# A change to a kernel

A Trainium2 kernel in Tile for eight cores. Each change is traced through the code before it is run; then its result is given, and at the end why.

## The inputs

From the reference program:

~~~python
D_MODEL = 1024
BATCH = 1
SEQ = 4096
DEPTH = 1
CHUNK = 64
N_MIXERS = 2
N_POOL_LAYERS = (DEPTH + N_MIXERS - 1) // N_MIXERS
N_GLA_LAYERS = DEPTH // N_MIXERS
POOL_WIDTH = D_MODEL
POOL_WINDOWS = (2, 4, 8, 16)
POOL_GROUPS = len(POOL_WINDOWS)
POOL_GROUP_DIM = POOL_WIDTH // POOL_GROUPS
GLA_HEADS = 4
GLA_KEY_WIDTH = D_MODEL // 2
GLA_VALUE_WIDTH = D_MODEL
GLA_HEAD_K = GLA_KEY_WIDTH // GLA_HEADS
GLA_HEAD_V = GLA_VALUE_WIDTH // GLA_HEADS
GLA_GATE_RANK = 16
GLA_GATE_NORMALIZER = 16.0
GLA_IN_WIDTH = 2 * GLA_KEY_WIDTH + 2 * GLA_VALUE_WIDTH + GLA_GATE_RANK
RMS_EPS = 1e-6
kernel_name = "hybrid_pool_gla_streaming_trunk"
_drawn_inputs = setup_float32
def setup_float32(seed: int = 0) -> dict:
    key = jax.random.key(0)
    ks = jax.random.split(key, 16)
    nrm = jax.random.normal
    f32 = jnp.float32
    NP, NG = N_POOL_LAYERS, N_GLA_LAYERS
    return {
        "x": nrm(ks[0], (BATCH, SEQ, D_MODEL), f32),
        "norm_w": 1.0 + 0.02 * nrm(ks[1], (DEPTH, D_MODEL), f32),
        "pool_in_w": nrm(ks[2], (NP, D_MODEL, 2 * POOL_WIDTH), f32) * D_MODEL ** -0.5,
        "pool_group_w": nrm(ks[3], (NP, POOL_GROUPS, POOL_GROUP_DIM, POOL_GROUP_DIM), f32) * POOL_GROUP_DIM ** -0.5,
        "pool_group_b": 0.02 * nrm(ks[4], (NP, POOL_GROUPS, POOL_GROUP_DIM), f32),
        "pool_scale": 1.0 + 0.1 * nrm(ks[5], (NP, POOL_WIDTH), f32),
        "pool_out_w": nrm(ks[6], (NP, POOL_WIDTH, D_MODEL), f32) * POOL_WIDTH ** -0.5,
        "gla_in_w": nrm(ks[7], (NG, D_MODEL, GLA_IN_WIDTH), f32) * D_MODEL ** -0.5,
        "gla_gk_w": nrm(ks[8], (NG, GLA_GATE_RANK, GLA_KEY_WIDTH), f32) * GLA_GATE_RANK ** -0.5,
        "gla_gk_b": 0.02 * nrm(ks[9], (NG, GLA_KEY_WIDTH), f32),
        "gla_head_norm_w": 1.0 + 0.02 * nrm(ks[10], (NG, GLA_HEAD_V), f32),
        "gla_out_w": nrm(ks[11], (NG, GLA_VALUE_WIDTH, D_MODEL), f32) * GLA_VALUE_WIDTH ** -0.5,
        "final_norm_w": 1.0 + 0.02 * nrm(ks[12], (D_MODEL,), f32),
    }
def setup_float32(seed=0):
    import zlib
    import numpy as np
    out = dict(_drawn_inputs(seed))
    spreads = {}
    factors = {'norm_w': 3.958, 'pool_group_b': 5.392, 'final_norm_w': 2.888}
    for name, (base, spread) in spreads.items():
        noise = np.random.default_rng([zlib.crc32(name.encode()), seed]).standard_normal(out[name].shape)
        drawn = base * np.exp(spread * noise) if base else spread * noise
        out[name] = __import__('jax').numpy.asarray(drawn.astype(out[name].dtype))
    for name, factor in factors.items():
        out[name] = (out[name] * factor).astype(out[name].dtype)
    return out
def setup_inputs():
    return {k: jnp.asarray(v).astype(jnp.bfloat16) for k, v in setup_float32(0).items()}
~~~

## The kernel

This version passes the check below.

~~~python
import numpy as np
import concourse.bass as bass
from concourse import masks, mybir
from concourse.libnrt import ArmIdentity
from concourse.replica_groups import get_dma_mask_from_physical
F32 = mybir.dt.float32
BF16 = mybir.dt.bfloat16
ACT = mybir.ActivationFunctionType
ALU = mybir.AluOpType
ENG = mybir.EngineType
WINDOWS = (2, 4, 8, 16)
EPS = 1e-6
HALO = 16
ROWS = 512
D = 1024
N_ARM = 128
LINKS = (0, 3, 1, 2)
ORDER = (6, 7, 4, 5, 2, 3, 0, 1)
def input_shard_spec():
    return {"x": (None, ("core_a", "core_b", "hbm"), None)}
def core_table():
    t = np.zeros((8, 130), np.float32)
    for c in range(8):
        t[c, 0] = 0.0 if c == 0 else 1.0
        for g, w in enumerate(WINDOWS):
            for s in range(16):
                t[c, 1 + g * 16 + s] = w / min(s + 1, w) if c == 0 else 1.0
    t[:, 65:129] = 1.0 - t[:, 1:65]
    t[:, 129] = t[:, 1] - 1.0
    return t
def mask_between(src, dst):
    return get_dma_mask_from_physical(src.rid * 8 + src.pnc, dst.rid * 8 + dst.pnc)
def kernel(tc, ins, outs):
    nc = tc.nc
    xr = ins["x"].rearrange("b (t p) d -> (b t) p d", p=128)
    dst = outs[0].rearrange("b (r t p) d -> t p (b r) d", t=4, p=128)
    in_rows = ins["pool_in_w"].rearrange("n d c -> (n d) c")
    in_w = ins["pool_in_w"].rearrange("n (k p) c -> p (n k) c", p=128)
    out_w = ins["pool_out_w"].rearrange("n (k p) c -> p (n k) c", p=128)
    g_w = ins["pool_group_w"].rearrange("n g (k p) c -> p (n g) k c", p=128)
    table = nc.inline_tensor(core_table(), name="core_table")
    where = {a.logical: a.pa for a in (ArmIdentity(k, n=N_ARM) for k in range(N_ARM))}
    with (
        tc.tile_pool(name="const", bufs=1) as cp,
        tc.tile_pool(name="work", bufs=2) as wp,
        tc.tile_pool(name="small", bufs=6) as sp,
        tc.psum_pool(name="pmm", bufs=8) as pmm,
        tc.manual_schedule(engines={ENG.PE, ENG.Activation, ENG.DVE, ENG.Pool, ENG.SP}),
    ):
        recv = cp.tile([128, 4, 7, D], BF16, name="recv")
        wf = cp.tile([128, 8, D], BF16, name="wf")
        xs = [cp.tile([128, D], BF16, name=f"x{t}") for t in range(4)]
        xh = cp.tile([HALO, D], BF16, name="xh")
        idb = cp.tile([128, 128], BF16, name="idb")
        zero = cp.tile([128, 512], BF16, name="zero")
        wg = cp.tile([128, 8, D], BF16, name="wg")
        wo = cp.tile([128, 8, D], BF16, name="wo")
        hal = wo[:HALO]
        ws = cp.tile([128, D], BF16, name="ws")
        mine = cp.tile([128, D], BF16, name="mine")
        gw = cp.tile([128, 4, 2, 256], BF16, name="gw")
        nwr = cp.tile([8, 128], BF16, name="nwr")
        gbr = cp.tile([16, 128], BF16, name="gbr")
        nw = cp.tile([128, 8], F32, name="nw")
        gbc = cp.tile([128, 16], F32, name="gbc")
        gb, sc = gbc[:, 0:8], gbc[:, 8:16]
        tab = cp.tile([128, 130], F32, name="tab")
        btab = cp.tile([128, 6, 16], F32, name="btab")
        srow = cp.tile([1, D], BF16, name="srow")
        gbs = cp.tile([128, 8], F32, name="gbs")
        fw = cp.tile([128, D], BF16, name="fw")
        fws = cp.tile([128, 512], BF16, name="fws")
        x3s = cp.tile([128, 2, 512], BF16, name="x3s")
        both = cp.tile([128, 64], F32, name="both")
        mhalf = cp.tile([128, 1], F32, name="mhalf")
        hT = cp.tile([128, 8, HALO + ROWS], BF16, name="hT")
        sg = cp.tile([128, 8, ROWS], BF16, name="sg")
        v = cp.tile([128, 8, 2 * HALO + ROWS], BF16, name="v")
        os_ = [cp.tile([128, D], BF16, name=f"o{t}") for t in range(4)]
        with tc.collective(
            replica_groups=[list(range(8))], shared_outs=[recv[:], wf[:], hal], sems=22
        ) as cc:
            nc.vector.memset(zero[:], 0.0)
            ones = sp.tile([1, 128], BF16, name="ones")
            warm = sp.tile([128, 1], BF16, name="warm")
            nc.sync.dma_start(out=xs[0][:], in_=xr[0])
            nc.scalar.dma_start(out=srow[:], in_=ins["pool_scale"][:])
            nc.scalar.activation(warm[:], zero[:, 0:1], ACT.Silu)
            nc.sync.dma_start(out=xs[1][:], in_=xr[1])
            nc.scalar.dma_start(out=nwr[:], in_=ins["norm_w"].rearrange("n (k p) -> (n k) p", p=128))
            nc.sync.dma_start(out=wg[:, :, 0:256], in_=in_w[:, :, D : D + 256])
            nc.sync.dma_start(out=xs[2][:], in_=xr[2])
            nc.sync.dma_start(out=xs[3][128 - HALO :, :], in_=xr[3, 128 - HALO :, :])
            pid = nc.sync.partition_id()
            nc.sync.dma_start(out=ws[:], in_=in_rows[bass.ds(pid * 128, 128), 0:D])
            nc.sync.dma_start(out=gw[:], in_=g_w)
            nc.sync.dma_start(out=wg[:, :, 256:512], in_=in_w[:, :, D + 256 : D + 512])
            nc.sync.dma_start(out=xs[3][: 128 - HALO, :], in_=xr[3, : 128 - HALO, :])
            for a in (512, 768):
                nc.sync.dma_start(out=wg[:, :, a : a + 256], in_=in_w[:, :, D + a : D + a + 256])
            nc.sync.dma_start(out=gbr[0:8, :], in_=ins["pool_group_b"].rearrange("n g (k p) -> (n g k) p", p=128))
            nc.sync.dma_start(out=gbr[8:16, :], in_=ins["pool_scale"].rearrange("n (k p) -> (n k) p", p=128))
            nc.sync.dma_start(out=tab[:], in_=table[bass.ds(pid, 1), :].to_broadcast([128, 130]))
            masks.make_identity(nc, idb[:])
            nc.gpsimd.memset(mhalf[:], -0.5)
            nc.gpsimd.tensor_tensor(both[:], idb[:, 0:64], idb[:, 64:128], ALU.add)
            ppid = nc.gpsimd.partition_id()
            nc.vector.memset(ones[:], 1.0)
            nc.vector.memset(v[:, :, 0 : 2 * HALO], 0.0)
            pw = pmm.tile([128, 512], F32, name="pm")
            def spin(n):
                for _ in range(n):
                    nc.tensor.matmul(pw[:], zero[:, 0:128], zero[:], start=True, stop=True)
            spin(8)
            pv = pmm.tile([128, 512], F32, name="pm")[:].bitcast(BF16).rearrange("p (k n) -> p k n", n=128)
            nc.tensor.transpose(pv[:, 0, 0:8], nwr[:], idb[:8, :8])
            spin(2)
            def divide_scale(banks):
                scb = wp.tile([128, D], F32, name="h")
                for g in range(4):
                    src = banks[g // 2][:, g % 2 * 256 : g % 2 * 256 + 256]
                    nc.scalar.activation(scb[:, g * 256 : (g + 1) * 256], src, ACT.Copy, scale=1.0 / WINDOWS[g])
                return scb
            def bias_table():
                pb = narrow()
                nc.tensor.transpose(pb[:, 0, 0:16], gbr[:], idb[:16, :16])
                nc.vector.tensor_copy(gbc[:], pb[:, 0, 0:16])
                nc.vector.tensor_tensor(gbs[:], gb, sc, ALU.mult)
                for m in range(2, 8):
                    nc.vector.tensor_scalar(
                        btab[:, m - 2], tab[:, 65 + m // 2 * 16 : 81 + m // 2 * 16], gbs[:, m : m + 1], None, ALU.mult
                    )
            def stats(src, n, split):
                ss = sp.tile([128, 2], F32, name="ss")
                ms = sp.tile([128, 1], F32, name="ms")
                junk = wp.tile([128, D], BF16, name="junk")
                if split:
                    junk2 = wp.tile([128, 512], BF16, name="junk2")
                    nc.scalar.activation(
                        junk[:n, 0:512], src[:n, 0:512], ACT.Square, scale=1.0 / 32.0, accum_out=ss[:n, 0:1]
                    )
                    nc.vector.scalar_tensor_tensor(
                        junk2[:n],
                        src[:n, 512:],
                        1.0 / 1024.0,
                        src[:n, 512:],
                        ALU.mult,
                        ALU.mult,
                        accum_out=ss[:n, 1:2],
                    )
                    nc.vector.scalar_tensor_tensor(ms[:n], ss[:n, 0:1], EPS, ss[:n, 1:2], ALU.add, ALU.add)
                else:
                    nc.scalar.activation(junk[:n], src[:n], ACT.Square, scale=1.0 / 32.0, accum_out=ss[:n, 0:1])
                    nc.vector.tensor_scalar(ms[:n], ss[:n, 0:1], EPS, None, ALU.add)
                rs = sp.tile([128, 1], F32, name="rs")
                nc.gpsimd.tensor_tensor(rs[:n], ms[:n], mhalf[:n], ALU.pow)
                return rs
            def normalize(src, rs, n, mask):
                xn = wp.tile([128, D], BF16, name="xn")
                if mask is None:
                    nc.vector.tensor_scalar(xn[:n], src[:n], rs[:n], None, ALU.mult)
                else:
                    nc.vector.tensor_scalar(xn[:n], src[:n], rs[:n], mask[:n], ALU.mult, ALU.mult)
                return xn
            def narrow():
                bank = pmm.tile([128, 512], F32, name="pm")
                return bank[:].bitcast(BF16).rearrange("p (k n) -> p k n", n=128)
            def turn(src, n, other=range(5, 8)):
                parts = (narrow(), narrow())
                for k in range(8):
                    nc.tensor.transpose(parts[k in other][:, k, :n], src[:n, k * 128 : (k + 1) * 128], idb[:n, :n])
                return parts
            def evacuate(pt, n, col, scalar=range(5, 8), vector=((0, 5),)):
                for k in scalar:
                    nc.scalar.activation(
                        hT[:, k, col : col + n], pt[k in scalar][:, k, :n], ACT.Copy, scale=nw[:, k : k + 1]
                    )
                for a, b in vector:
                    nc.vector.tensor_tensor(
                        hT[:, a:b, col : col + n],
                        pt[0][:, a:b, :n],
                        nw[:, a:b].unsqueeze(2).to_broadcast([128, b - a, n]),
                        ALU.mult,
                    )
            def gate(m, c0, n):
                pg = pmm.tile([128, 512], F32, name="pm")
                for k in range(8):
                    nc.tensor.matmul(
                        pg[:, :n],
                        wg[:, k, m * 128 : (m + 1) * 128],
                        hT[:, k, HALO + c0 : HALO + c0 + n],
                        start=k == 0,
                        stop=k == 7,
                    )
                nc.scalar.activation(sg[:, m, c0 : c0 + n], pg[:, :n], ACT.Silu)
            def fold_transpose():
                pt = turn(ws, 128, range(4, 8))
                wsT = wp.tile([128, 8, 128], BF16, name="wsT", bufs=1)
                nc.vector.tensor_copy(wsT[:, 0:4], pt[0][:, 0:4])
                nc.scalar.activation(wsT[:, 4:8], pt[1][:, 4:8], ACT.Copy)
                return wsT
            def fold_multiply(wsT, scb):
                for h in range(2):
                    pf = pmm.tile([128, 512], F32, name="pm")
                    for gg in range(2):
                        g = 2 * h + gg
                        for k in range(2):
                            nc.tensor.matmul(
                                pf[:, gg * 256 : (gg + 1) * 256],
                                wsT[:, 2 * g + k, :],
                                gw[:, g, k, :],
                                start=k == 0,
                                stop=k == 1,
                            )
                    cols = slice(h * 512, (h + 1) * 512)
                    nc.vector.tensor_tensor(mine[:, cols], pf[:], scb[:, cols], ALU.mult)
                inc = cc.remote_dma_broadcast_einops(wf[:], mine[:], remote_sem=cc.sems[1], repeat="R p f -> S p R f")
                cc.wait_inc(cc.sems[1], inc, acquire=[wf[:]])
            def give_halo():
                return cc.remote_dma_broadcast_einops(
                    hal, xs[3][128 - HALO :, :], remote_sem=cc.sems[0], repeat="R p f -> S p R f"
                )
            def take_halo():
                cc.wait_inc(cc.sems[0], halo_inc, acquire=[hal])
                nc.gpsimd.tensor_copy(xh[:].unsqueeze(1), hal[:, bass.ds((ppid + 7) % 8, 1), :])
            def load_rest():
                for a in (4, 0):
                    nc.scalar.dma_start(out=wo[:, a : a + 4, :], in_=out_w[:, a : a + 4, :])
                nc.scalar.dma_start(out=fw[:], in_=ins["final_norm_w"][:].unsqueeze(0).to_broadcast([128, D]))
                for i in range(2):
                    ps, cs = slice(64 * i, 64 * i + 64), slice(512 * i, 512 * i + 512)
                    nc.scalar.dma_start(out=x3s[ps], in_=xr[3, :, cs].rearrange("(s p) c -> p s c", s=2))
                    nc.scalar.dma_start(
                        out=fws[ps], in_=ins["final_norm_w"][cs].unsqueeze(0).to_broadcast([64, 512])
                    )
            sums, ys, zs, waiting, late = [], [], [], [], []
            def flush():
                while waiting:
                    waiting.pop(0)()
            def values(t, part, after=None):
                s0, s1 = t * 128, (t + 1) * 128
                b0 = 2 * HALO + s0
                if part == 0:
                    sums.append(wp.tile([128, 8, HALO + 128], F32, name="su"))
                    ys.append(wp.tile([128, 8, 128], BF16, name="y"))
                    zs.append(wp.tile([128, 8, 128], BF16, name="z"))
                su, y, z = sums[t], ys[t], zs[t]
                for p in range(2 * part, 2 * part + 2):
                    pair = ORDER[2 * p : 2 * p + 2]
                    g, w = pair[0] // 2, WINDOWS[pair[0] // 2]
                    ms = slice(pair[0], pair[1] + 1)
                    e0, e1 = (HALO - w if t == 0 else HALO + s0), HALO + s1
                    c0, c1 = HALO + e0, HALO + e1
                    for m in pair:
                        pv = pmm.tile([128, 512], F32, name="pm")
                        for k in range(8):
                            nc.tensor.matmul(
                                pv[:, : e1 - e0],
                                wf[:, k, m * 128 : (m + 1) * 128],
                                hT[:, k, e0:e1],
                                start=k == 0,
                                stop=k == 7,
                            )
                        nc.scalar.activation(v[:, m, c0:c1], pv[:, : e1 - e0], ACT.Copy)
                        if g:
                            nc.vector.tensor_tensor_scan(
                                su[:, m, HALO - (c1 - c0 - 128) :],
                                v[:, m, c0:c1],
                                v[:, m, c0 - w : c1 - w],
                                gbs[:, m : m + 1] if t == 0 else sums[t - 1][:, m, HALO + 127 : HALO + 128],
                                ALU.add,
                                ALU.subtract,
                            )
                        else:
                            nc.vector.scalar_tensor_tensor(
                                z[:, m, :],
                                v[:, m, b0 - 1 : c1 - 1],
                                gbs[:, m : m + 1],
                                v[:, m, b0:c1],
                                ALU.add,
                                ALU.subtract,
                            )
                        if waiting:
                            waiting.pop(0)()
                    def mix(g=g, w=w, ms=ms, c1=c1):
                        if t == 0 and g:
                            first = su[:, ms, HALO : 2 * HALO]
                            fix = tab[:, 1 + g * 16 : 17 + g * 16].unsqueeze(1).to_broadcast([128, 2, 16])
                            nc.vector.tensor_tensor(first, first, fix, ALU.mult)
                            nc.vector.tensor_tensor(first, first, btab[:, ms.start - 2 : ms.stop - 2], ALU.add)
                        elif t == 0:
                            nc.vector.scalar_tensor_tensor(
                                z[:, ms, 0:1], v[:, ms, b0 : b0 + 1], tab[:, 129:130], z[:, ms, 0:1], ALU.mult, ALU.add
                            )
                        if g:
                            nc.vector.scalar_tensor_tensor(
                                z[:, ms, :], v[:, ms, b0:c1], -float(w), su[:, ms, HALO:], ALU.mult, ALU.add
                            )
                    def product(ms=ms):
                        nc.vector.tensor_tensor(y[:, ms, :], z[:, ms, :], sg[:, ms, s0:s1], ALU.mult)
                    waiting.append(mix)
                    (waiting if t < 3 else late).append(product)
                    if after is not None:
                        after[p - 2 * part]()
            state = {}
            def project(t):
                po = [pmm.tile([128, 512], F32, name="pm") for _ in range(2)]
                h = wp.tile([128, D], F32, name="h")
                hf = wp.tile([128, D], BF16, name="xn")
                for part in (range(6), range(6, 8)):
                    for q in range(2):
                        qs = slice(q * 512, (q + 1) * 512)
                        for i in part:
                            k = ORDER[i]
                            nc.tensor.matmul(po[q][:], ys[t][:, k, :], wo[:, k, qs], start=i == 0, stop=i == 7)
                for q in range(2):
                    qs = slice(q * 512, (q + 1) * 512)
                    nc.vector.tensor_tensor(h[:, qs], po[q][:], xs[t][:, qs], ALU.add)
                    nc.gpsimd.tensor_tensor(hf[:, qs], h[:, qs], fw[:, qs], ALU.mult)
                state[t] = h, hf
            def project_last():
                class Part:
                    pass
                def begin(half):
                    a = Part()
                    a.half, a.h, a.hf = half, wp.tile([128, 512], F32, name="h"), wp.tile([128, 512], BF16, name="xn")
                    a.ss = sp.tile([128, 2], F32, name="ss")
                    a.junk = wp.tile([128, 512], BF16, name="junk")
                    return a
                def multiply(a, cs, x_too, meanwhile=None):
                    a.po = pmm.tile([128, 512], F32, name="pm")
                    rows = slice(64 * a.half, 64 * a.half + 64)
                    n = cs.stop - cs.start
                    steps = [(idb[:, rows], xs[3])] * x_too + [(ys[3][:, k, rows], wo[:, k]) for k in ORDER]
                    for i, (lhsT, rhs) in enumerate(steps):
                        for q in range(2):
                            nc.tensor.matmul(
                                a.po[64 * q : 64 * q + 64, :n],
                                lhsT,
                                rhs[:, q * 512 + cs.start : q * 512 + cs.stop],
                                start=i == 0,
                                stop=i == len(steps) - 1,
                            )
                        if i == 3 and meanwhile is not None:
                            meanwhile()
                def absorb(a, cs, i, x_too):
                    src = a.po[:, : cs.stop - cs.start]
                    if not x_too:
                        nc.vector.tensor_tensor(a.h[:, cs], src, x3s[:, a.half, cs], ALU.add)
                        src = a.h[:, cs]
                    nc.scalar.activation(a.junk[:, cs], src, ACT.Square, scale=1.0 / 32.0, accum_out=a.ss[:, i : i + 1])
                    return lambda: nc.vector.tensor_tensor(a.hf[:, cs], src, fws[:, cs], ALU.mult)
                def reduce(a, count, after=None):
                    total = pmm.tile([128, 512], F32, name="pm")
                    for q in range(2):
                        for i in range(count):
                            nc.tensor.matmul(
                                total[64 * q : 64 * q + 64, 0:1],
                                both[:],
                                a.ss[:, i : i + 1],
                                start=i == 0,
                                stop=i == count - 1,
                            )
                    ms = sp.tile([128, 1], F32, name="ms")
                    rs = sp.tile([128, 1], F32, name="rs")
                    nc.vector.tensor_scalar(ms[:], total[:, 0:1], EPS, None, ALU.add)
                    nc.gpsimd.tensor_tensor(rs[:], ms[:], mhalf[:], ALU.pow)
                    if after is not None:
                        after()
                    o = os_[3][:, a.half * 512 : a.half * 512 + 512]
                    nc.scalar.activation(o[:, 0:192], a.hf[:, 0:192], ACT.Copy, scale=rs[:])
                    nc.vector.tensor_scalar(o[:, 192:], a.hf[:, 192:], rs[:], None, ALU.mult)
                    deliver(3 + a.half)
                left, right = slice(0, 256), slice(256, 512)
                a, b = begin(0), begin(1)
                multiply(a, left, False)
                absorb(a, left, 0, False)()
                multiply(a, right, True)
                last = absorb(a, right, 1, True)
                multiply(b, left, False, lambda: reduce(a, 2, last))
                absorb(b, left, 0, False)()
                multiply(b, right, True)
                last = absorb(b, right, 1, True)
                reduce(b, 2, last)
            def rstd(t):
                h, hf = state[t]
                junk = wp.tile([128, D], BF16, name="junk")
                ss = sp.tile([128, 2], F32, name="ss")
                ms = sp.tile([128, 1], F32, name="ms")
                rs = sp.tile([128, 1], F32, name="rs")
                for q in range(2):
                    qs = slice(q * 512, (q + 1) * 512)
                    nc.scalar.activation(
                        junk[:, qs], h[:, qs], ACT.Square, scale=1.0 / 32.0, accum_out=ss[:, q : q + 1]
                    )
                nc.gpsimd.tensor_scalar(ms[:], ss[:, 0:1], ss[:, 1:2], EPS, ALU.add, ALU.add)
                nc.gpsimd.tensor_tensor(rs[:], ms[:], mhalf[:], ALU.pow)
                state[t] = hf, rs
            def finish(t):
                hf, rs = state[t]
                nc.vector.tensor_scalar(os_[t][:], hf[:], rs[:], None, ALU.mult)
                deliver(t)
            def deliver(n):
                t, small = min(n, 3), n >= 3
                part = slice(64 * n - 192, 64 * n - 128) if small else slice(0, 128)
                if small:
                    cols = slice(512 * n - 1536, 512 * n - 1024)
                    parcels = [
                        (os_[3][64 * q : 64 * q + 64, cols], slice(512 * q, 512 * q + 512)) for q in range(2)
                    ]
                else:
                    parcels = [(os_[t][:], slice(0, D))]
                for arm in tc.SwitchCoreId([ENG.Pool, ENG.SP], n=N_ARM):
                    r = arm.logical % 8
                    root = arm.logical - r
                    pa = where[root]
                    spread = {j: mask_between(where[root + j], pa) for j in range(8)}
                    far = {j: LINKS.index((where[root + j].pnc // 2) ^ (pa.pnc // 2)) for j in range(8)}
                    groups = ((0,), (1,), (2,), (3,))
                    pieces = [[j for j in range(1, 8) if far[j] in links] for links in groups]
                    base = 2 + 4 * n
                    if r == 0:
                        if n == 0:
                            cc.wait_entry_barrier(synchronizes=[])
                        for src, cs in parcels:
                            nc.sync.dma_start(out=dst[t, part, 0, cs], in_=src)
                        for i, ranks in enumerate(pieces):
                            total = sum(bin(spread[j]).count("1") for j in ranks) * len(parcels)
                            cc.wait_inc(cc.sems[base + i], total, acquire=[recv[part, t, j - 1] for j in ranks])
                            a, b = ranks[0], ranks[-1] + 1
                            for c, d in [(a, b)] if b - a == len(ranks) else [(j, j + 1) for j in ranks]:
                                nc.sync.dma_start(out=dst[t, part, c:d, :], in_=recv[part, t, c - 1 : d - 1])
                    else:
                        for i, ranks in enumerate(pieces):
                            if r in ranks:
                                for src, cs in parcels:
                                    cc.remote_dma(
                                        recv[part, t, r - 1, cs],
                                        src,
                                        remote_sem=cc.sems[base + i],
                                        pid=pa.pnc,
                                        routing_id=pa.rid,
                                        dma_engine_mask=spread[r],
                                    )
            rs0 = stats(xs[0], 128, True)
            rs1 = stats(xs[1], 128, True)
            xn0 = normalize(xs[0], rs0, 128, None)
            nc.vector.tensor_copy(nw[:], pv[:, 0, 0:8])
            first = range(4)
            pt0 = turn(xn0, 128, first)
            xn1 = normalize(xs[1], rs1, 128, None)
            evacuate(pt0, 128, HALO, first, ((4, 6), (6, 8)))
            banks = [pmm.tile([128, 512], F32, name="pm") for _ in range(2)]
            for q in range(2):
                nc.tensor.matmul(banks[q][:], ones[:], srow[:, q * 512 : (q + 1) * 512], start=True, stop=True)
            halo_inc = give_halo()
            pt1 = turn(xn1, 128)
            evacuate(pt1, 128, HALO + 128)
            rs2 = stats(xs[2], 128, True)
            for m in range(2):
                gate(m, 0, 128)
            wsT = fold_transpose()
            scb = divide_scale(banks)
            for m in range(2):
                gate(m, 128, 128)
            xn2 = normalize(xs[2], rs2, 128, None)
            fold_multiply(wsT, scb)
            pt2 = turn(xn2, 128)
            evacuate(pt2, 128, HALO + 256)
            take_halo()
            for m in (2, 3):
                gate(m, 0, 256)
            rs3 = stats(xs[3], 128, True)
            rsh = stats(xh, HALO, True)
            for m in range(4):
                gate(m, 256, 128)
            load_rest()
            xn3 = normalize(xs[3], rs3, 128, None)
            xnh = normalize(xh, rsh, HALO, tab[:, 0:1])
            pt3 = turn(xn3, 128)
            evacuate(pt3, 128, HALO + 384)
            pth = turn(xnh, HALO)
            evacuate(pth, HALO, 0)
            for m in (4, 5, 6):
                gate(m, 0, 256)
            bias_table()
            gate(7, 0, 256)
            values(0, 0)
            values(0, 1)
            values(1, 0)
            project(0)
            values(1, 1, [lambda: rstd(0), lambda: finish(0)])
            for m in ORDER[0:4]:
                gate(m, 256, 128)
            values(2, 0)
            project(1)
            values(2, 1, [lambda: rstd(1), lambda: finish(1)])
            for m in ORDER[0:2]:
                gate(m, 384, 128)
            flush()
            project(2)
            values(3, 0, [lambda: rstd(2), lambda: finish(2)])
            late[0]()
            values(3, 1)
            flush()
            for p in range(1, 4):
                for m in ORDER[2 * p : 2 * p + 2]:
                    gate(m, 384, 128)
                late[p]()
            project_last()
~~~

## The check

Each version is built for the chip and then run in the instruction-level simulator with its race detector on. The run must end, and the outputs must be finite and agree with the reference within bounds. A version can fail by a data race, a semaphore race, a deadlock, NaN or inf, wrong values, a read of memory that it has not written, or a refusal by the build. The simulator fills memory that was never written with NaN and refuses most reads of bytes that still belong to an earlier tile. Tile gives a tile its slot at its first write; tiles of one tag take their slots in the order in which the code first writes them, while other ready work may be reordered; a deadlock over slots is found when the kernel is built. The race detector takes semaphore waits and drains, with what follows from them, as order. Queue order serves between TensorE's matmuls and transposes, except in the row-tile case below; on another engine it does not order a compute instruction's write after an earlier compute instruction's read, whatever the distance. It also counts as data races, when nothing orders them, two engines on one PSUM bank and 32-partition quadrant, reads included; two matmuls from different row tiles of one tiling mode into one bank and quadrant; and two Pool instructions in which different Q7 cores both read or both write the same 16 partitions, the cores being counted from each operand's start partition. A wait on an engine's compute instruction covers its earlier compute instructions. Most reads of SBUF or PSUM bytes last written under another tensor's name are refused, padding included.

## Change 1, to the kernel above

~~~diff
--- before.py
+++ after.py
@@ -300,9 +300,23 @@
                         nc.vector.tensor_tensor(y[:, ms, :], z[:, ms, :], sg[:, ms, s0:s1], ALU.mult)
                     waiting.append(mix)
                     (waiting if t < 3 else late).append(product)
-                    if after is not None:
-                        after[p - 2 * part]()
+                    if after:
+                        after.pop(0)()
             state = {}
+            def rstd(t):
+                h, hf = state[t]
+                junk = wp.tile([128, D], BF16, name="junk")
+                ss = sp.tile([128, 2], F32, name="ss")
+                ms = sp.tile([128, 1], F32, name="ms")
+                rs = sp.tile([128, 1], F32, name="rs")
+                for q in range(2):
+                    qs = slice(q * 512, (q + 1) * 512)
+                    nc.scalar.activation(
+                        junk[:, qs], h[:, qs], ACT.Square, scale=1.0 / 32.0, accum_out=ss[:, q : q + 1]
+                    )
+                nc.gpsimd.tensor_scalar(ms[:], ss[:, 0:1], ss[:, 1:2], EPS, ALU.add, ALU.add)
+                nc.gpsimd.tensor_tensor(rs[:], ms[:], mhalf[:], ALU.pow)
+                state[t] = hf, rs
             def project(t):
                 po = [pmm.tile([128, 512], F32, name="pm") for _ in range(2)]
                 h = wp.tile([128, D], F32, name="h")
@@ -316,8 +330,9 @@
                 for q in range(2):
                     qs = slice(q * 512, (q + 1) * 512)
                     nc.vector.tensor_tensor(h[:, qs], po[q][:], xs[t][:, qs], ALU.add)
-                    nc.gpsimd.tensor_tensor(hf[:, qs], h[:, qs], fw[:, qs], ALU.mult)
+                    (nc.vector if q else nc.gpsimd).tensor_tensor(hf[:, qs], h[:, qs], fw[:, qs], ALU.mult)
                 state[t] = h, hf
+                rstd(t)
             def project_last():
                 class Part:
                     pass
@@ -350,26 +365,26 @@
                         src = a.h[:, cs]
                     nc.scalar.activation(a.junk[:, cs], src, ACT.Square, scale=1.0 / 32.0, accum_out=a.ss[:, i : i + 1])
                     return lambda: nc.vector.tensor_tensor(a.hf[:, cs], src, fws[:, cs], ALU.mult)
-                def reduce(a, count, after=None):
-                    total = pmm.tile([128, 512], F32, name="pm")
+                def total(a, count, after):
+                    both_sums = pmm.tile([128, 512], F32, name="pm")
                     for q in range(2):
                         for i in range(count):
                             nc.tensor.matmul(
-                                total[64 * q : 64 * q + 64, 0:1],
+                                both_sums[64 * q : 64 * q + 64, 0:1],
                                 both[:],
                                 a.ss[:, i : i + 1],
                                 start=i == 0,
                                 stop=i == count - 1,
                             )
                     ms = sp.tile([128, 1], F32, name="ms")
-                    rs = sp.tile([128, 1], F32, name="rs")
-                    nc.vector.tensor_scalar(ms[:], total[:, 0:1], EPS, None, ALU.add)
-                    nc.gpsimd.tensor_tensor(rs[:], ms[:], mhalf[:], ALU.pow)
-                    if after is not None:
-                        after()
+                    a.rs = sp.tile([128, 1], F32, name="rs")
+                    nc.vector.tensor_scalar(ms[:], both_sums[:, 0:1], EPS, None, ALU.add)
+                    nc.gpsimd.tensor_tensor(a.rs[:], ms[:], mhalf[:], ALU.pow)
+                    after()
+                def scale(a):
                     o = os_[3][:, a.half * 512 : a.half * 512 + 512]
-                    nc.scalar.activation(o[:, 0:192], a.hf[:, 0:192], ACT.Copy, scale=rs[:])
-                    nc.vector.tensor_scalar(o[:, 192:], a.hf[:, 192:], rs[:], None, ALU.mult)
+                    nc.scalar.activation(o[:, 0:192], a.hf[:, 0:192], ACT.Copy, scale=a.rs[:])
+                    nc.vector.tensor_scalar(o[:, 192:], a.hf[:, 192:], a.rs[:], None, ALU.mult)
                     deliver(3 + a.half)
                 left, right = slice(0, 256), slice(256, 512)
                 a, b = begin(0), begin(1)
@@ -377,25 +392,14 @@
                 absorb(a, left, 0, False)()
                 multiply(a, right, True)
                 last = absorb(a, right, 1, True)
-                multiply(b, left, False, lambda: reduce(a, 2, last))
-                absorb(b, left, 0, False)()
+                multiply(b, left, True, lambda: total(a, 2, last))
+                first = absorb(b, left, 0, True)
+                scale(a)
+                first()
                 multiply(b, right, True)
                 last = absorb(b, right, 1, True)
-                reduce(b, 2, last)
-            def rstd(t):
-                h, hf = state[t]
-                junk = wp.tile([128, D], BF16, name="junk")
-                ss = sp.tile([128, 2], F32, name="ss")
-                ms = sp.tile([128, 1], F32, name="ms")
-                rs = sp.tile([128, 1], F32, name="rs")
-                for q in range(2):
-                    qs = slice(q * 512, (q + 1) * 512)
-                    nc.scalar.activation(
-                        junk[:, qs], h[:, qs], ACT.Square, scale=1.0 / 32.0, accum_out=ss[:, q : q + 1]
-                    )
-                nc.gpsimd.tensor_scalar(ms[:], ss[:, 0:1], ss[:, 1:2], EPS, ALU.add, ALU.add)
-                nc.gpsimd.tensor_tensor(rs[:], ms[:], mhalf[:], ALU.pow)
-                state[t] = hf, rs
+                total(b, 2, last)
+                scale(b)
             def finish(t):
                 hf, rs = state[t]
                 nc.vector.tensor_scalar(os_[t][:], hf[:], rs[:], None, ALU.mult)
@@ -422,8 +426,12 @@
                     if r == 0:
                         if n == 0:
                             cc.wait_entry_barrier(synchronizes=[])
-                        for src, cs in parcels:
-                            nc.sync.dma_start(out=dst[t, part, 0, cs], in_=src)
+                        if small:
+                            nc.sync.dma_start(
+                                out=dst[3, part, 0, :].rearrange("p (h c) -> h p c", h=2), in_=os_[3][:, cols]
+                            )
+                        else:
+                            nc.sync.dma_start(out=dst[t, :, 0, :], in_=os_[t][:])
                         for i, ranks in enumerate(pieces):
                             total = sum(bin(spread[j]).count("1") for j in ranks) * len(parcels)
                             cc.wait_inc(cc.sems[base + i], total, acquire=[recv[part, t, j - 1] for j in ranks])
@@ -489,17 +497,17 @@
             values(0, 1)
             values(1, 0)
             project(0)
-            values(1, 1, [lambda: rstd(0), lambda: finish(0)])
+            values(1, 1, [lambda: finish(0)])
             for m in ORDER[0:4]:
                 gate(m, 256, 128)
-            values(2, 0)
             project(1)
-            values(2, 1, [lambda: rstd(1), lambda: finish(1)])
+            values(2, 0, [lambda: finish(1)])
+            values(2, 1)
             for m in ORDER[0:2]:
                 gate(m, 384, 128)
             flush()
             project(2)
-            values(3, 0, [lambda: rstd(2), lambda: finish(2)])
+            values(3, 0, [lambda: finish(2)])
             late[0]()
             values(3, 1)
             flush()
~~~

### Trace

1. The hunks in order.
 - `values`: `after[p - 2 * part]()` becomes `after.pop(0)()`, guarded by `if after`.
 - `rstd` moves up, text unchanged; tags `junk`, `ss`, `ms`, `rs`.
 - `project`: the `hf` product goes to Vector for q=1, and `rstd(t)` is called at the end.
 - `project_last`: `reduce` is split into `total` and `scale`. Half b's left part now takes x through the identity matmul. `scale(a)` is issued after the absorb of b's left part.
 - `deliver`, rank 0: the two small stores become one DMA with a rearranged destination, and the large store is respelled.
 - Main sequence: the `rstd` entries leave the lists, and `project(1)` moves in front of `values(2, 0)`.

2. `after.pop(0)`. `values(1, 1, [finish(0)])` runs p=2 and p=3. At p=2 the list has one entry, which is popped and run. At p=3 the list is empty and the guard skips it. With `after=None` the guard skips as well. The index use disappears, so a one-entry list is safe.

3. Is `rstd` fed in time? `project(t)` sets `state[t] = h, hf`, then `rstd(t)` reads h and replaces the entry with `hf, rs`; `finish(t)` unpacks `hf, rs`. Both halves of `h` are written in the q loop before the Square activations are issued. The Pool operations use `ss`, `ms`, `rs` and `mhalf`, all SBUF. Operands are legal and the values match the former order.

4. `hf` on Vector for q=1: `h[:, 512:1024]` F32, `fw[:, 512:1024]` BF16, output BF16, all SBUF and all starting at partition 0. `fw` is loaded in `load_rest`. No PSUM is touched by Pool. The semaphores between Pool, Vector and the later `finish` are Tile's to place. This closes.

5. `project_last`. For a, `multiply(a, left, False)`, its absorb, `multiply(a, right, True)` and its absorb fill `a.ss[:, 0:2]`. Then `multiply(b, left, True, ...)` has 1 + 8 = 9 steps. At i=3 it calls `total(a, 2, last)`, which takes a new `pm` bank, writes `a.rs`, and runs `last`, writing `a.hf[:, 256:512]`.
 `scale(a)` then reads `a.hf[:, 0:192]` and `[192:]` and `a.rs`, all written. `first()` writes `b.hf[:, 0:256]` from the bank of b's left part; `src` was captured at the absorb, so the later reassignment of `a.po` inside `multiply` does not change it. `b.h` is now never written or read, so it takes no slot. The x3s values for b are loaded and left unread, which is harmless.
 Open PSUM banks here are few against `bufs=8`: a right, b left, the sums, then b right.

6. The single store for rank 0. For n=3: `part` = rows 0 to 64, `cols` = 0 to 512. The destination `dst[3, part, 0, :]` is 64 x 1024, rearranged to h=2, p=64, c=512. The source is 128 x 512. Row 64q+p of the source goes to half q of row p, as `parcels` had it. For n=4: rows 64 to 128, `cols` 512 to 1024. Element counts agree (65536), while the shapes are 3-D against 2-D. The Trainium skill does not say whether the builder takes that pair; the printed lines do not decide it. The wait total still uses `len(parcels)`, which only counts the remote ranks' two DMAs each, and those are unchanged.

7. The moved `project(1)`: which products of `ys[1]` exist when it is issued? `project` reads `ys[t][:, k, :]` for all k, through `for part in (range(6), range(6, 8))` and `k = ORDER[i]`. Each y slice is written only by a `product` closure, for tiles 0 to 2 run when popped from `waiting`.
 Per p, `values` pops at most two entries, one after each m, and then appends `mix` and `product`.
 - `values(0, 0)`, p=0: nothing to pop; two appended. p=1: pops p0's mix and product; appends its own two.
 - `values(0, 1)`: p=2 pops p1's, p=3 pops p2's. Two remain: tile 0's p=3.
 - `values(1, 0)`: p=0 pops tile 0's p=3 pair, so ys[0] is complete. p=1 pops p0's. Then `project(0)` reads a full ys[0], which closes for t=0.
 - `values(1, 1)`: p=2 pops p1's pair, p=3 pops p2's pair, then appends tile 1's p=3 mix and product. Two entries remain.

8. Does anything between run those two? The next lines are `for m in ORDER[0:4]: gate(m, 256, 128)`, then `project(1)`. `gate` does not touch `waiting`, and neither does `project`. `flush()` stands only before `project(2)` and later. In the version before, `values(2, 0)` at p=0 popped the pair ahead of `project(1)`; that line now comes after.
 The missing pair is `ORDER[6:8]` = (0, 1), so `y[:, 0:2, :]` of tile 1 is not written when the matmuls at i=6 and i=7 read `ys[1][:, 0, :]` and `ys[1][:, 1, :]`.

9. Could Tile order it anyway? Dependencies are traced in program order: the matmul is recorded with no earlier writer of those slices, and the later product is a write after that read. The product is therefore placed after the matmul, never before.
 What do the bytes hold? Tag `y` is in `wp` with `bufs=2`; ys[0] has one slot, ys[1] the other for its first use. No previous tile of the tag used ys[1]'s slot, so columns k=0 and k=1 were never written. They hold the simulator's NaN fill. The read is certain on every core and every schedule, and both `po` banks receive it.

10. The other moved calls, briefly. `project(2)` follows `flush()`, which empties tile 2's p=3 pair, so ys[2] is full. `finish(1)` inside `values(2, 0)` at p=0 follows `rstd(1)`. Slots of `h` and `xn` are two each: project(2)'s `xn` needs hf0 free, and `finish(0)` is issued earlier, so no slot cycle appears.

11. Weighing. The certain fault is step 8: `project(1)` multiplies two never-written slices of `ys[1]`. It reads as unwritten memory; if the simulator lets the read pass, the same fault would appear as NaN in `h` and the output rows of tile 1, so E is the neighbouring label. A refusal over the 3-D against 2-D store in step 6 is only possible and would come at the build. The forecast is a read of memory that was never written.

Verdict before the run: it reads memory that it has not written, or goes out of bounds (chance of passing: 3 in 100).

### Result

The version read memory that it had not written, or went out of bounds.

~~~text
concourse.bass_interp.WorkerFailure: Worker process crashed during simulation: 1 (exit code 1), 2 (exit code 1), 3 (exit code 1), 4 (exit code 1), 5 (exit code 1), 6 (exit code 1), 7 (exit code 1), 8 (exit code 1)
Worker 1 raised RuntimeError: Attempt to read data for sbuf tensor y_618 (id: 78) accessed memory that's uninitialized
(The other workers' errors are in this exception's `raised`, and on stderr.)
~~~

## Trying a fix

Step 8 found it: `y_618` is tag `y`, here `ys[1]`, whose slices 0 and 1 are unwritten when `project(1)` reads them. The repair must issue tile 1's waiting pair first. A `flush()` there keeps the move, as before `project(2)`; `project(0)` needs none.

~~~diff
--- before.py
+++ after.py
@@ -501,4 +501,5 @@
             for m in ORDER[0:4]:
                 gate(m, 256, 128)
+            flush()
             project(1)
             values(2, 0, [lambda: finish(1)])
~~~

The flush issues the last `mix` and `product` of tile 1, whose `z`, `v` and `sg` slices are written, so `ys[1]` is full. `values(2, 0)` then starts with an empty list, and its later pops still run in order; no tile or slot is added. The build already took the 3-D against 2-D store. What may still be hidden is its execution, or a fault in the split tail, neither of which the failed run is known to have reached. Chance of passing: 87 in 100.

The patched version passed the check.

The pass confirms that the added `flush()` closes the fault, and that the rank 0 store and the split tail run in the simulator; the patched version was not run on a chip. It is a cure: `project(1)` stays in front of `values(2, 0)`. What it gives up is the spread of tile 1's last `mix` and `product` between the matmul groups of `values(2, 0)`. No hunk was tested alone.

## Why change 1 failed

The rule comes from the code: a `product` must be issued before the matmul that reads its slice, since a matmul issued first is recorded with no writer to wait for. Before the change, `values(2, 0)` stood in front of `project(1)` and popped the waiting pair at p=0. A chip would be harmed too: by the code, the matmuls would multiply whatever those bytes held, so tile 1's rows would be wrong. Not run.

The trace in hindsight. The forecast was right. Steps 7 and 8 decided it and hold. Step 9 correctly found that the slot of `ys[1]` had held no earlier tile. Step 6 left open whether the builder takes the 3-D against 2-D store: the failing version already reached the simulator with it, and the patched version keeps that store and passed, which settles the doubt. The same pass bears out the conclusions of steps 4, 5 and 10, as those lines are unchanged in it.

To carry over. When a consumer is moved across calls that drain a queue of deferred closures, count by hand which entries are still queued at its new place and which slices they write.
